# A change to a kernel

A Trainium2 kernel in Tile. Each change is traced through the code before it is run; then its result is given, and at the end why.

## The reference

~~~python
import numpy as np
def setup_inputs():
    batch = 8
    seq_len = 2048
    n_heads = 8
    d_head = 64
    return {
        "x": np.random.randn(batch, seq_len, n_heads, d_head).astype(np.float32),
        "cos": np.random.randn(seq_len, d_head // 2).astype(np.float32),
        "sin": np.random.randn(seq_len, d_head // 2).astype(np.float32),
    }
def reference(x: np.ndarray, cos: np.ndarray, sin: np.ndarray) -> np.ndarray:
    x1 = x[..., : x.shape[-1] // 2]
    x2 = x[..., x.shape[-1] // 2 :]
    cos = cos[None, :, None, :]
    sin = sin[None, :, None, :]
    out1 = x1 * cos - x2 * sin
    out2 = x1 * sin + x2 * cos
    return np.concatenate([out1, out2], axis=-1)
import numpy as _np_drawn
_drawn = setup_inputs
def setup_inputs():
    _np_drawn.random.seed(90595198)
    return _drawn()
~~~

## The kernel

This version passes the check below.

~~~python
import dataclasses
from contextlib import ExitStack
import concourse.bass as bass
import concourse.tile as tile
from concourse import bass_utils, mybir
from concourse._compat import with_exitstack
@with_exitstack
def kernel_body(
    ctx: ExitStack,
    tc: tile.TileContext,
    x: bass.AP,
    cos: bass.AP,
    sin: bass.AP,
    out: bass.AP,
):
    nc = tc.nc
    keep = tc.keep_in_program_order
    f32 = mybir.dt.float32
    PSUM = bass.MemoryType.PSUM
    B, S, H, D = x.shape
    Dh = D // 2
    P = 128
    HD = H * D
    R = S // P
    ROW = R * HD
    UNIT = 4 * HD
    NBUF = 5
    C = 512
    last = B - 1
    xv = x.rearrange("b (q r) h d -> b q (r h d)", q=P)
    ov = out.rearrange("b (q r) h d -> b q (r h d)", q=P)
    cos_src = cos.rearrange("(q r) d -> q r d", q=P)
    sin_src = sin.rearrange("(q r) d -> q r d", q=P)
    pool = ctx.enter_context(tc.tile_pool(name="sb", bufs=1))
    psum = ctx.enter_context(tc.tile_pool(name="ps", bufs=1, space=PSUM))
    def sb(name, shape):
        return pool.tile([P] + shape, f32, tag=name, name=name)
    cos_sb = sb("cos_sb", [R, Dh])
    sin_sb = sb("sin_sb", [R, Dh])
    sgn = sb("sgn", [R, 2, Dh])
    eye = sb("eye", [P])
    neye = sb("neye", [P])
    xts = [sb(f"xt{i}", [ROW]) for i in range(NBUF)]
    RING = 18
    t2 = sb("t2", [RING * HD])
    t1 = psum.tile([P, 5 * HD], f32, tag="t1", name="t1")
    cos_ps = psum.tile([P, R, Dh], f32, tag="cp", name="cos_ps")
    sin_ps = psum.tile([P, R, Dh], f32, tag="sp", name="sin_ps")
    o = psum.tile([P, HD], f32, tag="o", name="o")
    class Count:
        def __init__(self, name):
            self.sem = nc.alloc_semaphore(name)
            self.n = 0
        def by(self, ins, n=1):
            ins.then_inc(self.sem, n)
            self.n += n
            return self, self.n
    def wait(engine, point):
        engine.wait_ge(point[0].sem, point[1])
    crit = tc.tile_critical(no_gpsimd_drain=True)
    crit.__enter__()
    dve, prod, mm, act = (Count(n) for n in ("dve", "prod", "mm", "act"))
    pairs = [Count(f"pair{i}") for i in range(5)]
    landed = {}
    stored = {}
    read = [None] * RING
    known = {}
    def need(engine, *points):
        for count, v in points:
            if v > known.get((engine, count), 0):
                known[(engine, count)] = v
                engine.wait_ge(count.sem, v)
    age = [0] * RING
    tiles = 0
    def place(n, late):
        nonlocal tiles
        at = min(range(RING - n + 1), key=lambda i: max(age[i : i + n]))
        tiles += 1
        age[at : at + n] = [tiles + late] * n
        before = {}
        for p in filter(None, read[at : at + n]):
            before[p[0]] = max(p[1], before.get(p[0], 0))
        return at, list(before.items())
    def load(b):
        parts = [(0, 5), (5, 5), (10, 6)] if b == 0 else [(0, R)]
        if b >= NBUF:
            for point in stored[b - NBUF]:
                wait(nc.sync, point)
        for lo, n in parts:
            cols = slice(lo * HD, (lo + n) * HD)
            ins = nc.sync.dma_start(out=xts[b % NBUF][:, cols], in_=xv[b, :, cols])
            point = Count(f"ld{b}_{lo}").by(ins, 16)
            for r in range(lo, lo + n):
                landed[(b, r)] = point
            if b == 0 and lo == 0:
                cos_in = Count("cos_in").by(nc.sync.dma_start(out=cos_sb, in_=cos_src), 16)
        return cos_in if b == 0 else None
    def store(b, lo, n, needs):
        engine = nc.sync if b == last else nc.scalar
        for point in needs:
            wait(engine, point)
        cols = slice(lo * HD, (lo + n) * HD)
        ins = engine.dma_start(out=ov[b, :, cols], in_=xts[b % NBUF][:, cols])
        stored.setdefault(b, []).append(Count(f"st{b}_{lo}").by(ins, 16))
    sin_in = Count("sin_in").by(nc.scalar.dma_start(out=sin_sb, in_=sin_src), 16)
    cos_in = load(0)
    for b in range(1, NBUF):
        load(b)
    need(nc.gpsimd, prod.by(nc.gpsimd.memset(eye, 0.0)))
    eye_done = prod.by(
        nc.gpsimd.affine_select(
            out=eye,
            in_=eye,
            compare_op=mybir.AluOpType.not_equal,
            fill=1.0,
            base=0,
            pattern=[[-1, P]],
            channel_multiplier=1,
        )
    )
    wait(nc.scalar, sin_in)
    nsin_done = act.by(nc.scalar.mul(sgn[:, :, 0, :], sin_sb, -1.0))
    wait(nc.scalar, cos_in)
    wait(nc.scalar, landed[(0, 0)])
    known[(nc.vector, landed[(0, 0)][0])] = 16
    cos_done = act.by(nc.scalar.copy(cos_ps, cos_sb))
    sgn_done = act.by(nc.scalar.copy(sgn[:, :, 1, :], sin_sb))
    sin_done = act.by(nc.scalar.copy(sin_ps, sin_sb))
    wait(nc.scalar, eye_done)
    neye_done = act.by(nc.scalar.mul(neye, eye, -1.0))
    def repeat(table, n):
        dims = [table.ap[0][:], table.ap[1][:], [0, n]] + [d[:] for d in table.ap[2:]]
        return dataclasses.replace(table, ap=dims)
    def region(b, lo, n):
        return xts[b % NBUF][:, lo * HD : (lo + n) * HD]
    def products(at, n):
        return t2[:, at * HD : (at + n) * HD]
    def sines(b, lo, n, count, late):
        at, before = place(n, late)
        xt = region(b, lo, n)
        need(nc.gpsimd, *before, landed[(b, lo)])
        if (b, lo) == (0, 0):
            xu = xt.rearrange("p (g u d) -> p g u d", u=2, d=Dh)
            tu = products(at, n).rearrange("p (g u d) -> p g u d", u=2, d=Dh)
            for u, tab in ((1, sin_sb), (0, sgn[:, :, 0, :])):
                need(nc.gpsimd, sin_in if u else nsin_done)
                done = count.by(
                    nc.gpsimd.tensor_mul(
                        out=tu[:, :, u, :].rearrange("p (r h) d -> p r h d", h=H),
                        in0=xu[:, :, 1 - u, :].rearrange("p (r h) d -> p r h d", h=H),
                        in1=repeat(tab[:, lo : lo + n, :], H),
                    )
                )
            need(nc.gpsimd, sgn_done)
            return at, done
        x5 = xt.rearrange("p (r h u d) -> p r h u d", r=n, h=H, u=2)
        swapped = dataclasses.replace(
            x5, offset=x5.offset + Dh, ap=[d[:] for d in x5.ap[:3]] + [[-Dh, 2], x5.ap[4][:]]
        )
        out = products(at, n).rearrange("p (r h u d) -> p r h u d", r=n, h=H, u=2)
        ins = nc.gpsimd.tensor_mul(out=out, in0=swapped, in1=repeat(sgn[:, lo : lo + n], H))
        return at, count.by(ins)
    def times(out, table, b, lo, n):
        return nc.vector.tensor_mul(
            out=out.rearrange("p (r k d) -> p r k d", r=n, d=Dh),
            in0=region(b, lo, n).rearrange("p (r k d) -> p r k d", r=n, d=Dh),
            in1=repeat(table[:, lo : lo + n, :], 2 * H),
        )
    t1_read = cos_done
    copied = neye_done
    turn = 0
    def on_vector(b, lo, n):
        nonlocal t1_read, turn
        pair = pairs[turn]
        turn = (turn + 1) % len(pairs)
        at, done = sines(b, lo, n, pair, 0)
        need(nc.vector, landed[(b, lo)], t1_read)
        wait(nc.vector, pair.by(times(t1[:, : n * HD], cos_ps, b, lo, n)))
        t1_read = dve.by(
            nc.vector.tensor_add(out=region(b, lo, n), in0=t1[:, : n * HD], in1=products(at, n))
        )
        read[at : at + n] = [t1_read] * n
        return t1_read
    def on_tensor(b, lo, n, crossed=False):
        nonlocal copied
        if crossed:
            at, before = place(n, n // 2)
            need(nc.vector, landed[(b, lo)], *before, sin_done)
            need(nc.vector, dve.by(times(products(at, n), sin_ps, b, lo, n)))
        else:
            at, made = sines(b, lo, n, prod, n // 2)
            need(nc.vector, made)
            known[(nc.vector, landed[(b, lo)][0])] = 16
        wait(nc.tensor, dve.by(times(region(b, lo, n), cos_ps, b, lo, n)))
        xt, prods = region(b, lo, n), products(at, n)
        if crossed:
            xu, tu = (a.rearrange("p (g u d) -> p g u d", u=2, d=Dh) for a in (xt, prods))
            groups = [slice(j * 2 * H, (j + 1) * 2 * H) for j in range(n // 2)]
            work = [(xu[:, g, u], tu[:, g, 1 - u], eye if u else neye) for g in groups for u in range(2)]
        else:
            cols = [slice(j * HD, (j + 1) * HD) for j in range(n)]
            work = [(xt[:, c], prods[:, c], eye) for c in cols]
        for xj, tj, sign in work:
            wait(nc.tensor, copied)
            nc.tensor.matmul(o, eye, xj, start=True, stop=False)
            summed = mm.by(nc.tensor.matmul(o, sign, tj, start=False, stop=True))
            wait(nc.scalar, summed)
            src = o.rearrange("p (g d) -> p g d", d=Dh) if crossed else o
            copied = act.by(nc.scalar.copy(xj, src))
            read[at : at + n] = [summed] * n
        return copied
    PLANS = (
        "A5 A5 B1 A5",
        "C6 A5 A5",
        "B1 A5 A5 A5",
        "C6 A5 A5",
        "B1 A5 A5 A5",
        "B4 A5 A5 A2",
        "B1 A5 A5 A5",
        "B2 A5 A5 A4",
    )
    FIRST = [(0, 5), (5, 5), (10, 6)]
    LAST = [(0, 7), (7, 5), (12, 4)]
    wait(nc.tensor, eye_done)
    for b in range(B):
        plan, lo = [], 0
        for tile_ in PLANS[b].split():
            plan.append((tile_[0], lo, int(tile_[1])))
            lo += int(tile_[1])
        shares = {0: FIRST, last: LAST}.get(b, [(0, R)])
        done = {}
        for kind, lo, n in plan:
            point = on_vector(b, lo, n) if kind == "A" else on_tensor(b, lo, n, kind == "C")
            for r in range(lo, lo + n):
                done[r] = point
            while shares and all(r in done for r in range(shares[0][0], sum(shares[0]))):
                s0, sn = shares.pop(0)
                needs = {}
                for r in range(s0, s0 + sn):
                    count, v = done[r]
                    needs[count] = max(v, needs.get(count, 0))
                store(b, s0, sn, needs.items())
        if b + NBUF <= last:
            load(b + NBUF)
    for b in range(last + 1 - NBUF, B):
        for point in stored[b]:
            wait(nc.gpsimd, point)
    crit.__exit__(None, None, None)
_INS = ['x', 'cos', 'sin']
_OUTS = [((8, 2048, 8, 64), 'float32')]
def kernel(**inputs):
    import numpy as _np
    import concourse.bacc as _bacc
    import concourse.tile as _tile
    from concourse import mybir as _mybir
    from concourse.bass_utils import run_bass_kernel_spmd as _run
    nc = _bacc.Bacc("TRN2", target_bir_lowering=False, num_devices=1)
    arrays, args = {}, []
    for name in _INS:
        a = _np.ascontiguousarray(inputs[name])
        if a.dtype.kind in "iu":
            a = a.astype(_np.int64)
        arrays[f"in_{name}_dram"] = a
        args.append(nc.dram_tensor(f"in_{name}_dram", a.shape, _mybir.dt.from_np(a.dtype), kind="ExternalInput").ap())
    for i, (shape, dtype) in enumerate(_OUTS):
        dt = _mybir.dt.from_np(_np.dtype(dtype))
        args.append(nc.dram_tensor(f"out_{i}_dram", shape, dt, kind="ExternalOutput").ap())
    with _tile.TileContext(nc) as tc:
        kernel_body(tc, *args)
    r = _run(nc, [arrays], core_ids=[0])
    got = tuple(r.results[0][f"out_{i}_dram"] for i in range(len(_OUTS)))
    return got[0]
~~~

## The check

Each version is built for the chip and then run in the instruction-level simulator with its race detector on. The run must end, and the outputs must be finite and agree with the reference within bounds. A version can fail by a data race, a semaphore race, a deadlock, NaN or inf, wrong values, a read of memory that it has not written, or a refusal by the build. The simulator fills memory that was never written with NaN and refuses most reads of bytes that still belong to an earlier tile. Tile gives a tile its slot at its first write; tiles of one tag take their slots in the order in which the code first writes them, while other ready work may be reordered; a deadlock over slots is found when the kernel is built.

## Change 1, to the kernel above

~~~diff
--- before.py
+++ after.py
@@ -82,7 +82,7 @@
             before[p[0]] = max(p[1], before.get(p[0], 0))
         return at, list(before.items())
     def load(b):
-        parts = [(0, 5), (5, 5), (10, 6)] if b == 0 else [(0, R)]
+        parts = [(0, 4), (4, 4), (8, 8)] if b == 0 else [(0, R)]
         if b >= NBUF:
             for point in stored[b - NBUF]:
                 wait(nc.sync, point)
@@ -210,7 +210,7 @@
             read[at : at + n] = [summed] * n
         return copied
     PLANS = (
-        "A5 A5 B1 A5",
+        "A4 A4 A4 A4",
         "C6 A5 A5",
         "B1 A5 A5 A5",
         "C6 A5 A5",
@@ -219,8 +219,9 @@
         "B1 A5 A5 A5",
         "B2 A5 A5 A4",
     )
-    FIRST = [(0, 5), (5, 5), (10, 6)]
+    FIRST = [(0, 4), (4, 4), (8, 4), (12, 4)]
     LAST = [(0, 7), (7, 5), (12, 4)]
+    VSLOT = 1
     wait(nc.tensor, eye_done)
     for b in range(B):
         plan, lo = [], 0
@@ -242,6 +243,12 @@
                 store(b, s0, sn, needs.items())
         if b + NBUF <= last:
             load(b + NBUF)
+    final = stored[last][-1][0].sem
+    for engine, slot in ((nc.vector, VSLOT), (nc.scalar, 0), (nc.gpsimd, 0)):
+        engine.addr_align(128, offset=slot)
+        engine.wait_ge(final, 1)
+        for _ in range(6):
+            engine.nop()
     for b in range(last + 1 - NBUF, B):
         for point in stored[b]:
             wait(nc.gpsimd, point)
~~~

### Trace

**Step 1. The hunks.**
- Hunk 1: the batch-0 load is split as rows (0,4), (4,4), (8,8). It touches `xt0`, `landed[(0, r)]` and the semaphores `ld0_0`, `ld0_4`, `ld0_8`.
- Hunk 2: the batch-0 plan becomes "A4 A4 A4 A4". It touches `t2` slots, `t1`, `pairs` and `dve`, and removes the B1 tile, the first user of TensorE and `o`.
- Hunk 3: `FIRST` becomes four stores of 4 rows (`st0_0`, `st0_4`, `st0_8`, `st0_12`). `VSLOT = 1` is new.
- Hunk 4: on VectorE, ScalarE and GpSimd, it adds `addr_align`, `wait_ge(final, 1)` and six `nop`s, with `final = stored[last][-1][0].sem`.

**Step 2. Load parts against tiles.** R = 2048/128 = 16 and HD = 512. The parts cover rows 0–3, 4–7 and 8–15, all 16 rows. Each tile waits only on `landed[(b, lo)]`, so does any tile straddle two parts?
- Tile (0,4): rows 0–3, `ld0_0`.
- Tile (4,4): rows 4–7, `ld0_4`.
- Tile (8,4): rows 8–11, `ld0_8`.
- Tile (12,4): rows 12–15, and `landed[(0,12)]` is `ld0_8` at 16.

Each tile lies inside one part. `cos_in` is still issued at `lo == 0`. The line `known[(nc.vector, landed[(0, 0)][0])] = 16` rests on `t1_read = cos_done`, and `cos_done` follows `wait(nc.scalar, landed[(0, 0)])` on ScalarE. That chain covers `ld0_0`, which is exactly the rows the first tile reads.

**Step 3. The ring in batch 0.** `age` starts at zero, RING = 18 and late = 0.
- Tile 1: at = 0, slots 0–3 take age 1.
- Tile 2: at = 4, age 2.
- Tile 3: at = 8, age 3.
- Tile 4: at = 12, age 4.

Slots 16–17 keep age 0. `read` is all `None` for these, so `before` is empty and nothing is overwritten. `t1[:, : n * HD]` is 2048 fp32 columns, four banks of the five allocated.

**Step 4. The pair semaphores.** Tile 1 uses `pair0`. GpSimd increments it twice (u = 1, u = 0), `times` increments once, and VectorE waits `pair0 >= 3`. Tiles 2–4 use `pair1` to `pair3`, each waiting for 2. Every wait names the full count of all producers so far.

Batch 0 now takes four turns where it took three. Can a reused pair receive an increment before its earlier wait has passed? Batch 1 uses `pair4`, then `pair0` again. The ring for batch 1:
- C6, late 3: windows 0, 1 and 2 have maximum age 2, so at = 0 and slots 0–5 take age 8. `before` = dve point of tile 2.
- A5 (`pair4`): windows 6 and 7 have maximum 3, so at = 6, slots 6–10, age 6. `before` = tile 3's add.
- A5 (`pair0`): window 11 has maximum 4, so slots 11–15. `before` = tile 4's add.

`need(nc.gpsimd, *before, ...)` holds the new `pair0` increment until tile 4's add has completed, and that add follows tile 1's `pair0` wait on VectorE. The reuse is ordered.

Batch 2, with ages 8 on slots 0–5, 6 on 6–10, 7 on 11–15 and 0 on 16–17:
- B1 takes slot 16, age 8.
- A5 (`pair1`) takes slot 6 and needs the add of batch 1's first A tile, later than tile 2's wait.
- A5 (`pair2`) takes slot 11 and needs batch 1's last add, later than tile 3's wait.
- A5 (`pair3`) takes slot 0 and needs `mm`. GpSimd has by then already waited on batch 1's last add, which follows tile 4's wait.

These reuses close too. Later batches keep their plans and `place` derives `before` the same way; with five pairs of five rows against 18 slots, GpSimd must meet a ring wait before it returns to a pair.

**Step 5. The removed B1 tile.** It carried `wait(nc.tensor, copied)` with `copied = neye_done`, and `need(nc.vector, made)`. The first TensorE work is now batch 1's C6. There `wait(nc.tensor, copied)` still finds `copied = neye_done`, so `neye` is written before the first matmul with `sign = neye`. `need(nc.vector, landed[(b, lo)], *before, sin_done)` covers `sin_ps`, and `sin_done` follows `cos_done` on `act`. Does VectorE's read of `cos_ps` meet ScalarE in a bank? `cos_ps`, `sin_ps` and `o` are 2 KiB each under separate tags, and the first read follows `cos_done`. No needed order left with the B1 tile.

**Step 6. Batch-0 stores.** After each tile, `shares[0]` is complete and `store` waits on ScalarE for that tile's `dve` point. The shares cover rows 0–15 once each. `load(5)` waits on all four entries of `stored[0]` at 16 before it overwrites `xt0`. One store semaphore is added. The stores are sound.

**Step 7. `addr_align`.** The Trainium skill does not say what `addr_align(128, offset=slot)` emits or whether `offset=1` is accepted, and its definition is not printed. No finding is drawn from it.

**Step 8. The new wait.** `stored[7][-1]` is the point of `LAST`'s share (12,4), so `final` is `st7_12`. It has one producer, `Count(f"st{b}_{lo}").by(ins, 16)`, a DMA issued from `nc.sync` since `b == last`. The new line is `engine.wait_ge(final, 1)` on three engines.

Which event satisfies a wait for 1? The Trainium skill, "DMA: Bandwidth & Descriptors", states that a DMA's 16 is made of separate +1 writes from engines that finish independently, that only the full 16 means the data has landed, and that kernels should wait for multiples of 16. This store spans 128 partitions, so k = 16, and any one of sixteen increments can be the one that meets the threshold. The value 1 is not the end of any increment the code declares: the semaphore's only declared step is 0 to 16. Every other DMA wait in the kernel is for 16. This is a wait on a partial count of a DMA semaphore, present on every schedule.

**Step 9. What follows the wait.** Could it hang? `st7_12` is issued after `wait(nc.sync, point)` on the A4 add of batch 7, which precedes the new VectorE wait in queue order, so there is no cycle. Could it race on data? Only `nop`s follow, and they touch no memory. GpSimd then waits on `stored[3]` to `stored[7]` at 16, `st7_12` included, so the output has landed before the end. Values are unaffected.

**Step 10. Weighing.** Hunks 1–3 close: tiles sit inside load parts, ring and pair reuse are ordered, and `neye_done` still guards TensorE. Hunk 4 changes no data but adds three waits for 1 on a semaphore that a single DMA raises by 16 in sixteen unordered steps. With the race detector on, that wait is expected to be reported as a semaphore race at the end of the run. A refusal of `addr_align` would come earlier but rests on no printed line. If the simulator accepts any threshold inside one DMA's increment, the version would pass. The forecast is a semaphore race.

Verdict before the run: it fails with a semaphore race (chance of passing: 36 in 100).

### Result

The version failed with a semaphore race.

~~~text
SemaphoreRace: Activation (I-471) waits for semaphore $133 st7_12 >= 1, which can be met part-way through SP (I-430) (incremented it to 16): on hardware the wait may pass before all of it has landed.
~~~

## Trying a fix

Step 8 of the trace found this fault. The message's $133 is `st7_12`, which SP's last store (I-430) raises to 16. Activation's I-471 is the `engine.wait_ge(final, 1)` on ScalarE. The VectorE and GpSimd waits from the same loop line share the slip, so the threshold must become 16 there.

~~~diff
--- before.py
+++ after.py
@@ -247,5 +247,5 @@
     for engine, slot in ((nc.vector, VSLOT), (nc.scalar, 0), (nc.gpsimd, 0)):
         engine.addr_align(128, offset=slot)
-        engine.wait_ge(final, 1)
+        engine.wait_ge(final, 16)
         for _ in range(6):
             engine.nop()
~~~

One line serves all three engines, and 16 is the whole increment of the only DMA on `st7_12`, so no wait can pass part-way. The store depends on nothing after these waits, so no cycle arises. GpSimd later waits for the same 16, which is harmless. The build accepted `addr_align`, since the run reached the detector. The remaining risk is a second fault hidden behind the first. Chance of passing: 90 in 100.

The patched version passed the check.

The report named only Activation's wait; the pass confirms that with the threshold of 16 the check reports none of the three engines' waits, and that it finds no second fault behind the first; the patched version was not run on a chip. The patch cures the fault and keeps every hunk of the change. It gives up only the early release: the `nop`s now follow the whole store. The new load parts, the batch-0 plan and `FIRST` passed together, and no run tested them alone.

## Why change 1 failed

The deciding rule is in the Trainium skill, "DMA: Bandwidth & Descriptors": the full 16 alone shows that a DMA's data has landed. Before the change, every wait on a DMA took its threshold from the point that `Count.by(ins, 16)` returned; the new line bypassed that with a literal 1. By the code, an early pass on a chip would alter no data: `nop`s follow it, and GpSimd's closing waits ask for 16. This was not run on a chip.

The trace in hindsight. Step 8 decided it, and it holds. Step 7 drew nothing from the unprinted `addr_align`; the runs settle that the build accepts it with `offset=1`. The doubt in step 10, whether the simulator accepts a threshold inside one DMA's increment, is settled: it does not. Step 4 ran the ring by hand only through batch 2, and its closing sentence on later batches was argued, not counted. Its "five pairs of five rows" is inexact: the four A tiles of batch 0 have 4 rows, and the last of batches 5 and 7 have 2 and 4. Any five A tiles in a row still cover at least 21 rows, more than the 18 slots; the patched version passed with the ring and plans unchanged, and no race was reported there.

To carry over. When a change adds a wait on a semaphore that a DMA raises, resolve which DMA it is and check that the threshold is the value the semaphore holds once that whole DMA has landed (16 here, a multiple of 16 where earlier DMAs raised it too), even where only `nop`s follow the wait.
